# Sixth row buffer: set-up scratch placed inside the last buffer, store signalling and loop bounds reworked to match

A Trainium2 kernel in Tile, reviewed for correctness before it was run.

## The reference

~~~python
import numpy as np
def setup_inputs():
    B, H, S = (2, 8, 2112)
    max_rel = 16
    return {'logits': np.random.randn(B, H, S, S).astype(np.float32), 'rel_bias': np.random.randn(H, 2 * max_rel + 1).astype(np.float32)}
def reference(logits, rel_bias):
    B, H, S, _ = logits.shape
    max_rel = 16
    pos = np.arange(S)
    rel = pos[:, None] - pos[None, :]
    rel_clipped = np.clip(rel, -max_rel, max_rel) + max_rel
    bias = rel_bias[:, rel_clipped].copy()
    logits = logits + bias[None, :, :, :]
    logits = logits - logits.max(axis=-1, keepdims=True)
    exp = np.exp(logits)
    return (exp / exp.sum(axis=-1, keepdims=True)).astype(np.float32)
import numpy as _np_drawn
_drawn = setup_inputs
def setup_inputs():
    _np_drawn.random.seed(92544728)
    return _drawn()
~~~

## The kernel before

This version passed the check below.

~~~python
from contextlib import ExitStack
import concourse.bass as bass
import concourse.tile as tile
from concourse import bass_utils, mybir
from concourse._compat import with_exitstack
FP32 = mybir.dt.float32
INT32 = mybir.dt.int32
EXP = mybir.ActivationFunctionType.Exp
ALU = mybir.AluOpType
@with_exitstack
def kernel_body(
    ctx: ExitStack,
    tc: tile.TileContext,
    logits: bass.AP,
    rel_bias: bass.AP,
    out: bass.AP,
):
    nc = tc.nc
    P = 128
    B, H, S, S2 = logits.shape
    assert S == S2
    MR = 16
    W = 2 * MR + 1
    Q = P // (B * H)
    T = S // Q
    assert Q * B * H == P and T * Q == S and T % W == 0
    M = T // W
    R = 4
    HALF = 2
    BUFS = 5
    N = T // R
    assert N * R == T
    FW = S + T - 1
    NB = (FW - 2 * MR) // W
    assert NB * W + 2 * MR == FW
    RS = R * S
    NEAR = 7
    const = ctx.enter_context(tc.tile_pool(name="const", bufs=1))
    F = const.tile([P, FW], FP32, tag="F", name="F")
    rbP = const.tile([P, W], FP32, tag="rbP", name="rbP")
    qi = const.tile([P, NB], INT32, tag="qi", name="qi")
    mm = const.tile([P, NB], INT32, tag="mm", name="mm")
    qm = const.tile([P, NB], FP32, tag="qm", name="qm")
    eq = const.tile([P, NB], FP32, tag="eq", name="eq")
    lt = const.tile([P, NB], FP32, tag="lt", name="lt")
    gt = const.tile([P, NB], FP32, tag="gt", name="gt")
    rest = const.tile([P, NB], FP32, tag="rest", name="rest")
    L = [const.tile([P, RS], FP32, tag=f"L{u}", name=f"L{u}") for u in range(BUFS)]
    tot = [const.tile([P, R], FP32, tag=f"tot{u}", name=f"tot{u}") for u in range(BUFS)]
    def rows(t, start, run=RS):
        return bass.AP(
            tensor=t.tensor, offset=t.offset + start * S, ap=[[T * S, P], [1, run]]
        )
    section = ctx.enter_context(tc.tile_critical(name="rows"))
    loaded = [nc.alloc_semaphore(f"loaded{u}") for u in range(BUFS)]
    stored = [nc.alloc_semaphore(f"stored{u}") for u in range(BUFS)]
    table = nc.alloc_semaphore("table")
    blocks_ready = nc.alloc_semaphore("blocks_ready")
    strip = nc.alloc_semaphore("strip")
    added = nc.alloc_semaphore("added")
    summed = nc.alloc_semaphore("summed")
    inverted = nc.alloc_semaphore("inverted")
    scaled = nc.alloc_semaphore("scaled")
    def take(eng, sem, v):
        eng.wait_ge(sem, v).then_inc(sem, -v)
    def load(eng, u, start):
        eng.dma_start(out=L[u][:], in_=rows(logits, start)).then_inc(loaded[u], 16)
    def store(eng, u, start):
        eng.dma_start(out=rows(out, start), in_=L[u][:]).then_inc(stored[u], 16)
    def reload(eng, u, start):
        take(eng, stored[u], 16)
        load(eng, u, start)
    def add(eng, u, s0, start):
        x = L[u]
        x3 = bass.AP(
            tensor=x.tensor,
            offset=x.offset + (s0 + HALF - 1) * S,
            ap=[[list(x.ap[0])[0], P], [-S, HALF], [1, S]],
        )
        F3 = bass.AP(
            tensor=F.tensor,
            offset=(F.offset + T - HALF - s0) - start,
            ap=[[list(F.ap[0])[0], P], [1, HALF], [1, S]],
        )
        eng.tensor_tensor(out=x3, in0=x3, in1=F3, op=ALU.add).then_inc(added, 1)
    def exps(eng, u, first):
        for s0 in range(0, R, HALF):
            take(eng, added, 1)
            if s0 == 0:
                first()
            for i in range(s0, s0 + HALF):
                x = L[u][:, i * S : (i + 1) * S]
                e = eng.activation(out=x, in_=x, func=EXP, accum_out=tot[u][:, i : i + 1])
            e.then_inc(summed, 1)
    def vec(eng, u, start, last=False):
        take(eng, loaded[u], 16)
        for s0 in range(0, R, HALF):
            add(eng, u, s0, start)
        for s0 in range(0, R, HALF):
            take(eng, summed, 1)
            t = tot[u][:, s0 : s0 + HALF]
            eng.reciprocal(out=t, in_=t).then_inc(inverted, 1)
            take(eng, inverted, 1)
            for i in range(s0, s0 + HALF):
                x = L[u][:, i * S : (i + 1) * S]
                e = eng.tensor_scalar_mul(out=x, in0=x, scalar1=tot[u][:, i : i + 1])
        if last:
            e.then_inc(scaled, 1)
    def passes(eng, n0, n1, body):
        k = (n1 - n0) // BUFS * BUFS
        with eng.Fori(n0 * R, (n0 + k - BUFS) * R + 1, BUFS * R) as i:
            for u in range(BUFS):
                body((n0 + u) % BUFS, i + u * R)
        for n in range(n0 + k, n1):
            body(n % BUFS, n * R)
    def strip_of(eng):
        assert M * Q & (M * Q - 1) == 0
        low = rbP[:, W - 1 : W]
        high = rbP[:, 0:1]
        pitch = list(F.ap[0])[0]
        blocks = bass.AP(tensor=F.tensor, offset=F.offset + MR, ap=[[pitch, P], [W, NB], [1, W]])
        rev = bass.AP(
            tensor=rbP.tensor,
            offset=rbP.offset + W - 1,
            ap=[[list(rbP.ap[0])[0], P], [0, NB], [-1, W]],
        )
        def wide(t):
            return bass.AP(
                tensor=t.tensor, offset=t.offset, ap=[[list(t.ap[0])[0], P], [1, NB], [0, W]]
            )
        def step(ins):
            ins.then_inc(strip, 1)
            take(eng, strip, 1)
        take(eng, blocks_ready, 2)
        step(eng.tensor_single_scalar(out=qi[:], in_=qi[:], scalar=M * Q - 1, op=ALU.bitwise_and))
        step(eng.tensor_tensor(out=qm[:], in0=qi[:], in1=mm[:], op=ALU.subtract))
        for m, op in ((eq, ALU.is_equal), (lt, ALU.is_gt), (gt, ALU.is_lt)):
            step(eng.tensor_scalar(out=m[:], in0=qm[:], scalar1=0.0, scalar2=None, op0=op))
        take(eng, table, 16 * B)
        step(eng.tensor_scalar(out=rest[:], in0=lt[:], scalar1=low, scalar2=None, op0=ALU.mult))
        step(eng.tensor_copy(out=F[:, 0:MR], in_=low.to_broadcast([P, MR])))
        step(
            eng.scalar_tensor_tensor(
                out=rest[:], in0=gt[:], scalar=high, in1=rest[:], op0=ALU.mult, op1=ALU.add
            )
        )
        step(eng.tensor_copy(out=F[:, FW - MR : FW], in_=high.to_broadcast([P, MR])))
        step(eng.tensor_tensor(out=blocks, in0=wide(eq), in1=rev, op=ALU.mult))
        step(eng.tensor_tensor(out=blocks, in0=blocks, in1=wide(rest), op=ALU.add))
    with nc.Block() as block:
        @block.sync
        def _(eng):
            for r in range(R):
                eng.dma_start(
                    out=L[0][:, r * S : (r + 1) * S], in_=rows(logits, r, S)
                ).then_inc(loaded[0], 16)
            for u in range(1, BUFS):
                load(eng, u, u * R)
            passes(eng, BUFS, N, lambda u, start: reload(eng, u, start))
            for n in range(N - BUFS, N):
                take(eng, stored[n % BUFS], 16)
        @block.gpsimd
        def _(eng):
            eng.iota(qi[:], pattern=[[0, NB]], base=0, channel_multiplier=M).then_inc(
                blocks_ready, 1
            )
            eng.iota(mm[:], pattern=[[1, NB]], base=1 - M, channel_multiplier=0).then_inc(
                blocks_ready, 1
            )
        @block.scalar
        def _(eng):
            for b in range(B):
                eng.dma_start(
                    out=rbP[b * H * Q : (b + 1) * H * Q],
                    in_=bass.AP(
                        tensor=rel_bias.tensor,
                        offset=rel_bias.offset,
                        ap=[[W, H], [0, Q], [1, W]],
                    ),
                ).then_inc(table, 16)
            def out_of(*ns):
                return lambda: [store(eng, n % BUFS, n * R) for n in ns]
            exps(eng, 0, out_of())
            for n in range(1, NEAR - 1):
                exps(eng, n % BUFS, out_of(n - 1))
            exps(eng, (NEAR - 1) % BUFS, out_of())
            passes(
                eng,
                NEAR,
                N - 2,
                lambda u, start: exps(
                    eng, u, lambda: store(eng, (u - 2) % BUFS, start - 2 * R)
                ),
            )
            exps(eng, (N - 2) % BUFS, out_of(N - 4, N - 3))
            exps(eng, (N - 1) % BUFS, out_of(N - 2))
            take(eng, scaled, 1)
            store(eng, (N - 1) % BUFS, (N - 1) * R)
        @block.vector
        def _(eng):
            strip_of(eng)
            eng.wait_ge(loaded[0], 16 * R).then_inc(loaded[0], 16 - 16 * R)
            passes(eng, 0, N - 1, lambda u, start: vec(eng, u, start))
            vec(eng, (N - 1) % BUFS, (N - 1) * R, last=True)
_INS = ['logits', 'rel_bias']
_OUTS = [((2, 8, 2112, 2112), 'float32')]
def kernel(**inputs):
    import numpy as _np
    import concourse.bacc as _bacc
    import concourse.tile as _tile
    from concourse import mybir as _mybir
    from concourse.bass_utils import run_bass_kernel_spmd as _run
    nc = _bacc.Bacc("TRN2", target_bir_lowering=False, num_devices=1)
    arrays, args = {}, []
    for name in _INS:
        a = _np.ascontiguousarray(inputs[name])
        if a.dtype.kind in "iu":
            a = a.astype(_np.int64)
        arrays[f"in_{name}_dram"] = a
        args.append(nc.dram_tensor(f"in_{name}_dram", a.shape, _mybir.dt.from_np(a.dtype), kind="ExternalInput").ap())
    for i, (shape, dtype) in enumerate(_OUTS):
        dt = _mybir.dt.from_np(_np.dtype(dtype))
        args.append(nc.dram_tensor(f"out_{i}_dram", shape, dt, kind="ExternalOutput").ap())
    with _tile.TileContext(nc) as tc:
        kernel_body(tc, *args)
    r = _run(nc, [arrays], core_ids=[0])
    got = tuple(r.results[0][f"out_{i}_dram"] for i in range(len(_OUTS)))
    return got[0]
~~~

## The change

The kernel adds a relative-position bias and takes a row softmax, streaming four rows per partition through a ring of SBUF buffers. This version deepens the ring from five to six so that loads can run further ahead of compute. To make room, the seven small tiles used to build the bias strip `F` become slices of the last buffer, and a new semaphore `made` holds that buffer's first load until the strip is finished. Every pass now signals `scaled` and every store takes it, so the vector engine can run all 66 passes in one uniform loop.

~~~diff
--- before.py
+++ after.py
@@ -26,28 +26,26 @@
     assert Q * B * H == P and T * Q == S and T % W == 0
     M = T // W
     R = 4
     HALF = 2
-    BUFS = 5
+    BUFS = 6
     N = T // R
     assert N * R == T
     FW = S + T - 1
     NB = (FW - 2 * MR) // W
     assert NB * W + 2 * MR == FW
     RS = R * S
-    NEAR = 7
+    NEAR = 4
     const = ctx.enter_context(tc.tile_pool(name="const", bufs=1))
     F = const.tile([P, FW], FP32, tag="F", name="F")
     rbP = const.tile([P, W], FP32, tag="rbP", name="rbP")
-    qi = const.tile([P, NB], INT32, tag="qi", name="qi")
-    mm = const.tile([P, NB], INT32, tag="mm", name="mm")
-    qm = const.tile([P, NB], FP32, tag="qm", name="qm")
-    eq = const.tile([P, NB], FP32, tag="eq", name="eq")
-    lt = const.tile([P, NB], FP32, tag="lt", name="lt")
-    gt = const.tile([P, NB], FP32, tag="gt", name="gt")
-    rest = const.tile([P, NB], FP32, tag="rest", name="rest")
     L = [const.tile([P, RS], FP32, tag=f"L{u}", name=f"L{u}") for u in range(BUFS)]
     tot = [const.tile([P, R], FP32, tag=f"tot{u}", name=f"tot{u}") for u in range(BUFS)]
+    qi, mm, qm, eq, lt, gt, rest = (
+        L[BUFS - 1][:, NB * m : NB * (m + 1)] for m in range(7)
+    )
+    qi = qi.bitcast(INT32)
+    mm = mm.bitcast(INT32)
     def rows(t, start, run=RS):
         return bass.AP(
             tensor=t.tensor, offset=t.offset + start * S, ap=[[T * S, P], [1, run]]
         )
@@ -56,8 +54,9 @@
     stored = [nc.alloc_semaphore(f"stored{u}") for u in range(BUFS)]
     table = nc.alloc_semaphore("table")
     blocks_ready = nc.alloc_semaphore("blocks_ready")
     strip = nc.alloc_semaphore("strip")
+    made = nc.alloc_semaphore("made")
     added = nc.alloc_semaphore("added")
     summed = nc.alloc_semaphore("summed")
     inverted = nc.alloc_semaphore("inverted")
     scaled = nc.alloc_semaphore("scaled")
@@ -65,8 +64,9 @@
         eng.wait_ge(sem, v).then_inc(sem, -v)
     def load(eng, u, start):
         eng.dma_start(out=L[u][:], in_=rows(logits, start)).then_inc(loaded[u], 16)
     def store(eng, u, start):
+        take(eng, scaled, 1)
         eng.dma_start(out=rows(out, start), in_=L[u][:]).then_inc(stored[u], 16)
     def reload(eng, u, start):
         take(eng, stored[u], 16)
         load(eng, u, start)
@@ -91,9 +91,9 @@
             for i in range(s0, s0 + HALF):
                 x = L[u][:, i * S : (i + 1) * S]
                 e = eng.activation(out=x, in_=x, func=EXP, accum_out=tot[u][:, i : i + 1])
             e.then_inc(summed, 1)
-    def vec(eng, u, start, last=False):
+    def vec(eng, u, start):
         take(eng, loaded[u], 16)
         for s0 in range(0, R, HALF):
             add(eng, u, s0, start)
         for s0 in range(0, R, HALF):
@@ -103,10 +103,9 @@
             take(eng, inverted, 1)
             for i in range(s0, s0 + HALF):
                 x = L[u][:, i * S : (i + 1) * S]
                 e = eng.tensor_scalar_mul(out=x, in0=x, scalar1=tot[u][:, i : i + 1])
-        if last:
-            e.then_inc(scaled, 1)
+        e.then_inc(scaled, 1)
     def passes(eng, n0, n1, body):
         k = (n1 - n0) // BUFS * BUFS
         with eng.Fori(n0 * R, (n0 + k - BUFS) * R + 1, BUFS * R) as i:
             for u in range(BUFS):
@@ -131,41 +130,44 @@
         def step(ins):
             ins.then_inc(strip, 1)
             take(eng, strip, 1)
         take(eng, blocks_ready, 2)
-        step(eng.tensor_single_scalar(out=qi[:], in_=qi[:], scalar=M * Q - 1, op=ALU.bitwise_and))
-        step(eng.tensor_tensor(out=qm[:], in0=qi[:], in1=mm[:], op=ALU.subtract))
+        step(eng.tensor_single_scalar(out=qi, in_=qi, scalar=M * Q - 1, op=ALU.bitwise_and))
+        step(eng.tensor_tensor(out=qm, in0=qi, in1=mm, op=ALU.subtract))
         for m, op in ((eq, ALU.is_equal), (lt, ALU.is_gt), (gt, ALU.is_lt)):
-            step(eng.tensor_scalar(out=m[:], in0=qm[:], scalar1=0.0, scalar2=None, op0=op))
+            step(eng.tensor_scalar(out=m, in0=qm, scalar1=0.0, scalar2=None, op0=op))
         take(eng, table, 16 * B)
-        step(eng.tensor_scalar(out=rest[:], in0=lt[:], scalar1=low, scalar2=None, op0=ALU.mult))
+        step(eng.tensor_scalar(out=rest, in0=lt, scalar1=low, scalar2=None, op0=ALU.mult))
         step(eng.tensor_copy(out=F[:, 0:MR], in_=low.to_broadcast([P, MR])))
         step(
             eng.scalar_tensor_tensor(
-                out=rest[:], in0=gt[:], scalar=high, in1=rest[:], op0=ALU.mult, op1=ALU.add
+                out=rest, in0=gt, scalar=high, in1=rest, op0=ALU.mult, op1=ALU.add
             )
         )
         step(eng.tensor_copy(out=F[:, FW - MR : FW], in_=high.to_broadcast([P, MR])))
         step(eng.tensor_tensor(out=blocks, in0=wide(eq), in1=rev, op=ALU.mult))
         step(eng.tensor_tensor(out=blocks, in0=blocks, in1=wide(rest), op=ALU.add))
+        eng.sem_inc(made, 1)
     with nc.Block() as block:
         @block.sync
         def _(eng):
             for r in range(R):
                 eng.dma_start(
                     out=L[0][:, r * S : (r + 1) * S], in_=rows(logits, r, S)
                 ).then_inc(loaded[0], 16)
             for u in range(1, BUFS):
+                if u == BUFS - 1:
+                    take(eng, made, 1)
                 load(eng, u, u * R)
             passes(eng, BUFS, N, lambda u, start: reload(eng, u, start))
             for n in range(N - BUFS, N):
                 take(eng, stored[n % BUFS], 16)
         @block.gpsimd
         def _(eng):
-            eng.iota(qi[:], pattern=[[0, NB]], base=0, channel_multiplier=M).then_inc(
+            eng.iota(qi, pattern=[[0, NB]], base=0, channel_multiplier=M).then_inc(
                 blocks_ready, 1
             )
-            eng.iota(mm[:], pattern=[[1, NB]], base=1 - M, channel_multiplier=0).then_inc(
+            eng.iota(mm, pattern=[[1, NB]], base=1 - M, channel_multiplier=0).then_inc(
                 blocks_ready, 1
             )
         @block.scalar
         def _(eng):
@@ -193,16 +195,14 @@
                 ),
             )
             exps(eng, (N - 2) % BUFS, out_of(N - 4, N - 3))
             exps(eng, (N - 1) % BUFS, out_of(N - 2))
-            take(eng, scaled, 1)
             store(eng, (N - 1) % BUFS, (N - 1) * R)
         @block.vector
         def _(eng):
             strip_of(eng)
             eng.wait_ge(loaded[0], 16 * R).then_inc(loaded[0], 16 - 16 * R)
-            passes(eng, 0, N - 1, lambda u, start: vec(eng, u, start))
-            vec(eng, (N - 1) % BUFS, (N - 1) * R, last=True)
+            passes(eng, 0, N, lambda u, start: vec(eng, u, start))
 _INS = ['logits', 'rel_bias']
 _OUTS = [((2, 8, 2112, 2112), 'float32')]
 def kernel(**inputs):
     import numpy as _np
~~~

## The check

The check is the build for the chip, then a run in the instruction-level simulator with its race detector on. The run must end, and the outputs must be finite and agree with the reference within bounds. The ways it can end:

A. it passes
B. a data race: two accesses to the same memory (SBUF, PSUM or DRAM) that nothing orders, a PSUM bank conflict among them
C. a semaphore race: a wait that different increments can meet, or an increment or clear that is not ordered with a wait and can change what the wait sees
D. deadlock or hang: instructions wait on each other for ever, whether the build finds the cycle, the simulator stops, or the run times out
E. NaN or inf turns up in an output or on the way
F. wrong values: finite, but they differ from the reference by more than the check allows
G. a read of memory that was never written or still holds another tile's data, or an access out of bounds
H. the build refuses the kernel: no space, an operand or instruction that the hardware rules do not allow, or a check of the builder such as low-precision accumulation
I. the chip stops the program with an error

## The review, before the run

The constants are Q=8, T=264, M=8, N=66, FW=2375, NB=71 and RS=8448, which is 33,792 bytes per partition per buffer.

**SBUF space.** This is the tightest place.
- Six `L` tiles take 202,752 bytes, `F` 9,500, `rbP` 132, and six `tot` tiles 16 each.
- Rounded to 32 bytes per partition, the sum is 202,752 + 9,504 + 160 + 192 = 212,608. The Trainium skill's SBUF page leaves about 208 KiB after descriptor scratch, so about 200 bytes remain.
- Keeping the seven small tiles separate would add 2,016 bytes and overflow, which explains the aliasing.
- If tiles were rounded to 128 bytes instead, the sum would be 213,376 and the build would refuse it.

**Scratch in `L[5]`.**
- Seven slices of 71 columns occupy columns 0–496 without overlap. The two int32 views keep four-byte elements, so alignment and shape hold.
- `wide(t)` takes pitch and offset from the slice, so it reads with pitch 8448 at the right column.
- The GpSimd iotas fill `qi` and `mm` completely. Vector waits `take(eng, blocks_ready, 2)` before using them.
- Every vector step completes through `strip` before the next starts. `eng.sem_inc(made, 1)` follows the last `take(eng, strip, 1)`, so it cannot fire while an operation still reads `eq` or `rest`.
- Sync takes `made` before `load(eng, 5, 20)`. The load therefore follows every scratch access.
- No cycle arises: strip building needs only GpSimd and the `rbP` loads on the scalar queue. The loads of buffers 0–4 are already issued.

**`scaled`.**
- Vector increments it once per pass, 66 times. Stores cover n=0 and 1 in the prologue, 2–61 in the loop, 62 and 63 together, 64, then 65: 66 takes.
- At pass n≥4 the take follows `take(eng, added, 1)` for n. That increment comes after vector's scale of n-1, so in the loop passes (n=4 to 63) two counts are present and the oldest belongs to n-2, the buffer being stored.
- Vector's increment for n needs `summed` from n, which comes after that take. Increments and takes therefore do not overlap.
- Only the final store really waits, and `vec(65)` supplies its count.

**`added` and `summed`.** Two increments and two takes per pass, unchanged.

**`loaded` and `stored`.**
- Each slot sees 11 loads and 11 vector takes. Slot 0's four initial DMAs reach 64 and are reduced to 16.
- Each slot sees 11 stores. Sync takes 10 in the loop and one at the end.
- A reload of n waits for the store of n-6, which itself followed the scaling. Load against old write or read is closed.

**Loop bounds.**
- Sync: `Fori(24, 241, 24)`, 10 trips, n=6–65.
- Scalar: `Fori(16, 233, 24)`, 10 trips, n=4–63. The slot `(u - 2) % BUFS` matches `start - 2 * R`.
- Vector: `Fori(0, 241, 24)`, 11 trips, n=0–65.
- No loop leaves a remainder, and each start slot agrees with `n % 6`.

**Addresses.**
- The largest start is 260. The `F3` offset bottoms at 264-2-2-260 = 0.
- The top is at n=0, s0=0: 262+1+2111 = 2374, the last column of `F`.
- `rows` ends at (260+4)·S = T·S, exactly its partition's share.

**`tot[u]`.** ScalarE rewrites it only after `added` for the new pass, which follows vector's last read of the old values.

**Numerics.** The bias table, exp without max subtraction, reciprocal and scaling are unchanged from the passing version.

**Instruction forms.** Vector operands all start at partition 0. No PSUM is used. `sem_inc` and the slice `bitcast` are new calls, but nothing about their use looks illegal.

The place that deserves least trust is the SBUF total, with about 200 bytes of margin. The new ordering through `made` and `scaled` closes on every path traced.

Chances: A 0.82, B 0.03, C 0.03, D 0.02, E 0.01, F 0.02, G 0.01, H 0.05, I 0.01.

Forecast: A.

## The result

The version passed the check. It also gave the right result on a Trainium2 chip.

## An earlier try

An earlier version of this change failed with a semaphore race:

~~~text
SemaphoreRace: DVE (I-249) waits for semaphore $115 made >= 1 but is not ordered after SP (I-85) (decremented it to 0), which can make it false again after DVE (I-247) (incremented it to 1) met it: on hardware the wait may pass before that, after it, or never.
~~~

From that version to this one:

~~~diff
--- before.py
+++ after.py
@@ -145,8 +145,8 @@
         )
         step(eng.tensor_copy(out=F[:, FW - MR : FW], in_=high.to_broadcast([P, MR])))
         step(eng.tensor_tensor(out=blocks, in0=wide(eq), in1=rev, op=ALU.mult))
-        eng.tensor_tensor(out=blocks, in0=blocks, in1=wide(rest), op=ALU.add).then_inc(made, 1)
-        eng.wait_ge(made, 1)
+        step(eng.tensor_tensor(out=blocks, in0=blocks, in1=wide(rest), op=ALU.add))
+        eng.sem_inc(made, 1)
     with nc.Block() as block:
         @block.sync
         def _(eng):
~~~

## Which parts matter

Each of these was run through the same check:

- the change without its part at lines 69 to 108 (from `eng.dma_start(out=rows(out, start), in_=L[u][:]).then_inc(stored[u], 1`) of the kernel before: failed with a data race ("RaceCondition: Single-core race (core 0) / READ(L5_65) without proper synchronization with prior op WRITE(L5_65) which is Activation instruction #328, but this READ is only synchronized with Activation instructions through #326. The current op is SDMA packets on HWDGE queue of Activation (qActDynamicHW) engines 0,1,2,3,4,5,6,7,8,9,10,11,12,13,14,15 (#67 on engine 0). / Prior Instruction I-205 : ACT Activation out=[dt.float32@L5_65_set:[[8448, 128], [1, 2112]], dt.float32@tot5_71_set:[[4, 128], [1, 1]]] in=[dt.float32@L5_65_set:[[8448, 128], [1, 2112]], 0")

## Why

**Handing `L[5]` from scratch to data.** The seven set-up slices now live in `L[BUFS - 1]`, which sync also loads.
- GpSimd writes `qi` and `mm`, and vector waits for both with `take(eng, blocks_ready, 2)`.
- Every vector step, the last one included, goes through `step`, which increments `strip` on completion and takes it back.
- Only then does vector run `eng.sem_inc(made, 1)`. Sync runs `take(eng, made, 1)` before the load for `u == BUFS - 1`, so the load follows every scratch access.

The earlier try shows one way in which this handoff must not be built. There the last operation incremented `made` itself, and vector then ran `eng.wait_ge(made, 1)`. Sync's `take` also waits on `made` and lowers it to 0, and nothing ordered vector's wait before that decrement. The tool reported that vector's wait "may pass before that, after it, or never". The passing version gives vector's own wait to `strip`, which only vector waits on, and leaves `made` with one waiter, sync. Removing the `made` wait altogether was not run.

**Storing only finished buffers.** `store` now begins with `take(eng, scaled, 1)`, and each `vec` ends with `e.then_inc(scaled, 1)`.

The final store, n = 65, follows `exps` directly in the scalar queue. No other wait stands between them, because the separate `take(eng, scaled, 1)` there was removed. The run that left out lines 69 to 108 had neither the take in `store` nor the increment on every pass. It failed with a data race: a DMA on the Activation queue reads `L5_65` without being ordered after an activation that writes it. Buffer 65 % 6 is 5, so the final store fits this report. That match is an inference, since the message names no pass.

The earlier stores already follow `take(eng, added, 1)` of a later pass, whose add vector issues after the scaling of the stored buffer. The kernel before passed on that order, with a `scaled` wait only before its last store. Whether the take is needed in any store but the last was not run.

**Counts of `scaled`.** Vector gives 66 increments, one per pass.
- Scalar stores n = 0 and 1 in the prologue, 2 to 61 in the loop, 62 and 63 in pass 64, 64 in pass 65, and 65 at the end: 66 takes.
- At each loop pass two counts are present and one is taken. Pass 64 takes both that it finds, and pass 65 takes the one from pass 64.
- The increment for n needs `summed` from n, whose activations follow the take in `exps` of n. So the increments and the takes in one pass are ordered.
- No cycle arises, because each store inside `exps` is for an earlier pass. A store of n itself placed in `first()` of pass n would wait on a `vec` that waits on those activations (not run).

**Ring of six.** Sync runs n = 6 to 65, scalar 4 to 63 and vector 0 to 65, which is 10, 10 and 11 full trips of six. The slot is `(n0 + u) % BUFS`, so it matches n % 6 on every trip. A reload takes `stored[u]`, which the store of n − 6 raised.

**Space.** By the sizes in the code, rounded to 32 bytes, the tiles total 212,608 bytes per partition. The 208 KiB that the Trainium skill's SBUF page gives as usable is 212,992. The build accepted the kernel, so it fits; the exact margin is not shown. Keeping the small tiles separate would add 2,016 bytes and exceed that figure (not run).

**Not settled.** No run isolates the aliasing, the loop bounds or `NEAR`; they rest on the trace above and on the pass.

## On a chip

The chip run gave the right result, but a simulator pass does not by itself show that a Vector operation reading what the one before it wrote is safe on silicon without a semaphore; the Trainium skill's page "VectorE: DVE Perf Modes" reports stale reads of a `[P,1]` scalar in that case. By the code, this kernel puts `take(eng, inverted, 1)` between the reciprocal and the scaling, and `strip` between the set-up steps.

## The review in hindsight

The forecast was right. Two steps decided it. For `scaled`, the review counted 66 increments against 66 takes and showed that "Vector's increment for n needs `summed` from n, which comes after that take". It also saw that "Only the final store really waits", and the run without that part raced on a buffer that fits the final store.

For `made`, it noted that `sem_inc` follows the last take of `strip` and that sync takes `made` before the load. It did not say that `made` has exactly one waiter. That is the property the earlier try lacked, and it is what closes the semaphore race, so letter C rested there on less than the code offers.

The SBUF total, named as least trustworthy, held. The failures shown came from the signalling.

## What to carry to other kernels

When a semaphore is taken by subtracting, check that no other engine waits on the same value: a second waiter that is not ordered before the subtraction can be a semaphore race, even if the producer only waits for its own operation. Give the producer's self-wait its own semaphore and the handoff another, and check that a handoff increment standing alone comes after that wait: by itself it does not show that the operation before it is complete. When a ring's signalling is reworked, look first at the last store, which has no later pass to order it, and count increments against takes over prologue, loop and tail.
